# A change to a kernel

A Trainium2 kernel in Tile for eight cores. Each change is traced through the code before it is run; then its result is given, and at the end why.

## The inputs

From the reference program:

~~~python
D_MODEL = 1024
BATCH = 1
SEQ = 1024
DEPTH = 2
N_A = DEPTH // 2
N_B = DEPTH - N_A
HEAD_DIM = 64
MIX_WIDTH = D_MODEL
MEM_LEN = 256
MEM_HEADS = 4
MEM_WIDTH = MEM_HEADS * HEAD_DIM
MAIN_WIDTH = MIX_WIDTH - MEM_WIDTH
POOL_WINDOWS = (2, 4, 8, 16)
POOL_GROUPS = len(POOL_WINDOWS)
POOL_GROUP_DIM = MAIN_WIDTH // POOL_GROUPS
SWA_Q_HEADS = MAIN_WIDTH // HEAD_DIM
SWA_KV_HEADS = 4
SWA_GROUP = SWA_Q_HEADS // SWA_KV_HEADS
KV_WIDTH = 2 * SWA_KV_HEADS * HEAD_DIM
MEM_KV_WIDTH = 2 * MEM_WIDTH
WINDOW = 128
BLOCK = 128
D_FF = 4 * D_MODEL
EPS = 1e-6
kernel_name = "yoco_pool_swa_sink_hybrid"
_drawn_inputs = setup_float32
def setup_float32(seed: int = 0) -> dict:
    key = jax.random.key(0)
    ks = jax.random.split(key, 20)
    f32 = jnp.float32
    def nrm(k, shape, scale):
        return jax.random.normal(k, shape, f32) * scale
    def gain(k, shape):
        return 1.0 + 0.02 * jax.random.normal(k, shape, f32)
    return {
        "x": nrm(ks[0], (BATCH, SEQ, D_MODEL), 1.0),
        "mem": nrm(ks[1], (BATCH, MEM_LEN, D_MODEL), 1.0),
        "norm_mix": gain(ks[2], (DEPTH, D_MODEL)),
        "w_in": nrm(ks[3], (DEPTH, D_MODEL, MIX_WIDTH), D_MODEL ** -0.5),
        "pool_w": nrm(ks[4], (N_A, POOL_GROUPS, POOL_GROUP_DIM, POOL_GROUP_DIM), POOL_GROUP_DIM ** -0.5),
        "pool_scale": gain(ks[5], (N_A, MAIN_WIDTH)),
        "kv_norm": gain(ks[6], (D_MODEL,)),
        "w_kv": nrm(ks[7], (D_MODEL, KV_WIDTH), D_MODEL ** -0.5),
        "k_norm": gain(ks[8], (HEAD_DIM,)),
        "q_norm": gain(ks[9], (N_B, HEAD_DIM)),
        "sinks": nrm(ks[10], (N_B, SWA_Q_HEADS), 0.5),
        "mem_norm": gain(ks[11], (DEPTH, D_MODEL)),
        "w_mem_kv": nrm(ks[12], (DEPTH, D_MODEL, MEM_KV_WIDTH), D_MODEL ** -0.5),
        "mem_q_norm": gain(ks[13], (DEPTH, HEAD_DIM)),
        "mem_k_norm": gain(ks[14], (DEPTH, HEAD_DIM)),
        "w_out": nrm(ks[15], (DEPTH, MIX_WIDTH, D_MODEL), MIX_WIDTH ** -0.5),
        "norm_mlp": gain(ks[16], (DEPTH, D_MODEL)),
        "w_up": nrm(ks[17], (DEPTH, D_MODEL, D_FF), D_MODEL ** -0.5),
        "w_down": nrm(ks[18], (DEPTH, D_FF, D_MODEL), D_FF ** -0.5),
    }
def setup_float32(seed=0):
    import zlib
    import numpy as np
    out = dict(_drawn_inputs(seed))
    spreads = {}
    factors = {'norm_mix': 3.985,
     'pool_scale': 4.198,
     'kv_norm': 8.0,
     'k_norm': 8.0,
     'q_norm': 8.0,
     'sinks': 200.0,
     'mem_norm': 8.0,
     'mem_q_norm': 8.0,
     'mem_k_norm': 8.0,
     'norm_mlp': 2.696}
    for name, (base, spread) in spreads.items():
        noise = np.random.default_rng([zlib.crc32(name.encode()), seed]).standard_normal(out[name].shape)
        drawn = base * np.exp(spread * noise) if base else spread * noise
        out[name] = __import__('jax').numpy.asarray(drawn.astype(out[name].dtype))
    for name, factor in factors.items():
        out[name] = (out[name] * factor).astype(out[name].dtype)
    return out
def setup_inputs():
    return {k: jnp.asarray(v).astype(jnp.bfloat16) for k, v in setup_float32(0).items()}
~~~

## The kernel

This version passes the check below. Parts that the changes do not touch are left out, as marked.

~~~python
from contextlib import ExitStack
from concourse import bass, mybir
from concourse.libnrt import PhysicalAddress
from concourse.replica_groups import get_dma_mask_from_physical, logical_to_physical_core_id
F32 = mybir.dt.float32
F16 = mybir.dt.float16
BF = mybir.dt.bfloat16
ACT = mybir.ActivationFunctionType
OP = mybir.AluOpType
AX = mybir.AxisListType
EPS = 1e-6
NEG = -1.0e30
# ... lines 13 to 23 left out
def _body(tc, ins, outs, es):
    nc = tc.nc
    pe, dve, act, gp, sp = nc.tensor, nc.vector, nc.scalar, nc.gpsimd, nc.sync
    out = outs[0]
    cst = es.enter_context(tc.sbuf_pool(name="cst", bufs=1))
    wts = es.enter_context(tc.sbuf_pool(name="wts", bufs=1))
    per = es.enter_context(tc.sbuf_pool(name="per", bufs=1))
    wk = es.enter_context(tc.sbuf_pool(name="wk", bufs=2))
    ps = es.enter_context(tc.psum_pool(name="ps", bufs=2))
    def mm_ps(name):
        return ps.tile([128, 512], F32, name=name, tag="mm", bufs=6)
    def at_ps(name):
        return ps.tile([128, 512], F32, name=name, tag="mm", bufs=6)
    def tr_ps(name):
        return ps.tile([128, 8, 128], F16, name=name, tag="tr", bufs=2)
    pid = nc.partition_id()
# ... lines 40 to 48 stand in the diff
    wmk = [wts.tile([128, 8, 2, 128], BF, name="wmk0", tag="wmk0"), wts.tile([128, 8, 2, 128], BF, name="wmk1")]
    wo = [wts.tile([128, 4, 1024], BF, name="wo0", tag="wo"), None]
    wb = wts.tile([128, 4, 384], BF, name="wb")
    grow = cst.tile([32, 128], BF, name="grow")
    grow2 = cst.tile([70, 128], BF, name="grow2")
    G_MIX, G_MEM = (0, 8), (16, 24)
    G_MLP, G_KV, G_PS, G_MQ, G_MK, G_Q, G_K = (32, 40), 48, 56, 96, 98, 100, 101
# ... lines 56 to 69 stand in the diff
    gp.iota(par[:], [[0, 4], [1, 2]], base=0, channel_multiplier=0, allow_small_or_imprecise_dtypes=True)
    idc = cst.tile([128, 2], F32, name="idc")
    eps = cst.tile([128, 1], F32, name="eps")
    gp.memset(eps[:], EPS)
    ident = cst.tile([128, 128], F16, name="ident")
    gp.memset(ident[:], 1.0)
    gp.affine_select(out=ident[:], in_=ident[:], pattern=[[-1, 128]], compare_op=OP.is_equal, fill=0.0,
                     base=0, channel_multiplier=1)
    identb = cst.tile([128, 128], BF, name="identb")
    gp.tensor_copy(out=identb[:], in_=ident[:])
    gp.tensor_copy(out=idc[:, 0:1], in_=ids[:, bass.ds(pid, 1)])
    gp.tensor_copy(out=idc[:, 1:2], in_=par[:].rearrange("p a b -> p (a b)")[:, bass.ds(pid, 1)])
# ... lines 82 to 86 left out
    gp.dma_start(out=grow2[64:66, 0:64], in_=ins["mem_q_norm"][:, :])
    gp.dma_start(out=grow2[66:68, 0:64], in_=ins["mem_k_norm"][:, :])
    gp.dma_start(out=grow2[68:69, 0:64], in_=ins["q_norm"][:, :])
    gp.dma_start(out=grow2[69:70, 0:64], in_=ins["k_norm"][:].rearrange("(a c) -> a c", a=1))
    gp.dma_start(out=grow2[24:27, :], in_=ins["pool_scale"][0].rearrange("(c p) -> c p", p=128))
    gp.dma_start(out=grow2[0:16, :], in_=ins["norm_mlp"][:, :].rearrange("l (c p) -> (l c) p", p=128))
    gp.dma_start(out=grow2[16:24, :], in_=ins["kv_norm"][:].rearrange("(c p) -> c p", p=128))
    sink_raw = cst.tile([128, 6], BF, name="sink_raw")
    gp.dma_start(out=sink_raw[:], in_=ins["sinks"][0:1, :].to_broadcast([128, 6]))
# ... lines 96 to 99 left out
    gate = []
    def after(d, ins, why):
        tc.add_manual_dep(d.ins, ins.ins.name,
                          mybir.DependencyInfo(mybir.DependencyClass.Sync, mybir.DependencyReason.DATA), reason=why)
    def load(out_, in_):
        depth = ahead[0]
        d = sp.dma_start(out=out_, in_=in_)
        inflight.append(d)
        if gate:
            after(d, gate.pop(), "an exchange goes first")
        if len(inflight) > depth:
            after(d, inflight[-1 - depth], "bounded queue ahead of the exchanges")
# ... lines 112 to 123 left out
    def load_pair_cols(dst, src):
        v = src.rearrange("(c p) n -> p c n", p=128)
        for a in range(2):
            load(dst[:, :, a, :], v[:, :, bass.ds(t_ * 128 + 256 * a, 128)])
    def load_wo(l):
# ... lines 129 to 131 left out
        if l == 0:
            load(wo[l][:, 0:3, :], v[bass.ds(t_ * 384, 384), :].rearrange("(c p) n -> p c n", p=128))
        else:
            for a in range(2):
                load(wo[l][64 * a:64 * a + 64, 0:3, :], v[bass.ds(t_ * 384 + 192 * a, 192), :].rearrange("(c p) n -> p c n", p=64))
        load(wo[l][:, 3, :], v[bass.ds(t_ * 128 + 768, 128), :])
    wu = [[None] * 8, [None] * 8]
    wd = [[None] * 8, [None] * 8]
    def load_up(l, rng=range(8)):
        v = ins["w_up"][l].rearrange("(c p) n -> p c n", p=128)
        for i in rng:
# ... lines 143 to 152 stand in the diff
    load(wb[:, 0, 0:192], pw[0, 0:128, :])
    load(wb[0:64, 1, 0:192], pw[0, 128:192, :])
    load(wb[64:128, 2, 192:384], pw[1, 0:64, :])
# ... lines 156 to 162 stand in the diff
        i = slot[0]
        slot[0] += 1
        for arm in tc.SwitchCoreId([mybir.EngineType.Pool], n=128):
            L = arm.logical
            tgt = logical_to_physical_core_id(L - L % 8 + step(L % 8))
            pa = PhysicalAddress.from_phys(tgt)
            m = get_dma_mask_from_physical(arm.pa.phys, tgt)
            coll[0].remote_dma(dst, src, remote_sem=coll[0].sems[i], pid=pa.pnc, routing_id=pa.rid,
                          dma_engine_mask=m)
            inv = next(r for r in range(8) if step(r) == L % 8)
# ... lines 173 to 178 stand in the diff
        for arm in tc.SwitchCoreId([mybir.EngineType.Pool], n=128):
            L = arm.logical
            base, r = L - L % 8, L % 8
            tgt = logical_to_physical_core_id(base)
            pa = PhysicalAddress.from_phys(tgt)
            if r >= 2 and r % 2 == n:
                hs = slice(512 * n, 512 * n + 512)
                coll[0].remote_dma(gat[b][:, r // 2 - 1, hs], src[:, hs], remote_sem=coll[0].sems[i], pid=pa.pnc,
                                   routing_id=pa.rid, dma_engine_mask=get_dma_mask_from_physical(arm.pa.phys, tgt))
            if r == 0:
                tot = sum(get_dma_mask_from_physical(logical_to_physical_core_id(base + q), tgt).bit_count()
                          for q in range(2 + n, 8, 2))
                coll[0].wait_inc(coll[0].sems[i], tot, acquire=[gat[b][:, :, 512 * n:512 * n + 512]], expected_ns=2000)
# ... lines 192 to 205 left out
    def gb(base, n=128, cnt=8):
        return gcol(base, cnt).unsqueeze(2).to_broadcast([128, cnt, n])
    def small(name, n=1):
        return wk.tile([128, n], F32, name=name, tag=name, bufs=4)
    uid = [0]
    def keep(n=1):
        uid[0] += 1
        return cst.tile([128, n], F32, name=f"k{uid[0]}")
    class Stats:
# ... lines 215 to 225 left out
        def close(self, whole=False):
# ... lines 227 to 233 left out
        def need(self, *keys):
            n, ln = self.n, self.t["ln"]
            for key in keys:
                t = self.t[key] = keep()
                if key == "rs":
                    act.activation(out=t[0:n, :], in_=ln[0:n, :], func=ACT.Exp, scale=-0.5)
                elif key == "rs2":
                    act.activation(out=t[0:n, :], in_=ln[0:n, :], func=ACT.Exp, scale=-1.0)
                elif key == "nhl":
                    dve.tensor_scalar(out=t[0:n, :], in0=ln[0:n, :], scalar1=-0.5, scalar2=None, op0=OP.mult)
# ... lines 244 to 250 stand in the diff
    class Transposer:
        def __init__(self, src, n, idn):
            self.src, self.n, self.idn, self.tp = src, n, idn, [None, None]
        def pe(self, hf):
            n = self.n
            tp = self.tp[hf] = ps.tile([128, 4, 128], self.src.dtype, name="tp", tag="tr", bufs=2)
# ... lines 257 to 259 left out
        def evac(self, hf, dst, g0):
# ... lines 261 to 265 left out
    class KeyNorm:
        def __init__(self, kps, sts, col, dst):
            self.kps, self.sts, self.col, self.dst, self.n = kps, sts, col, dst, 128 * len(sts)
        def square(self):
            self.sq = wk.tile([128, 256], BF, name="ksq", tag="ksq")
            act.activation(out=self.sq[:, 0:self.n], in_=self.kps, func=ACT.Square)
        def mean(self):
            self.mp = mm_ps("ms_ps")
            for i, st in enumerate(self.sts):
                sl = slice(128 * i, 128 * i + 128)
                pe.matmul(self.mp[:, sl], bdo[:], self.sq[:, sl], start=True, stop=False)
                pe.matmul(self.mp[:, sl], onesb[:], st.t["dg"][:], start=False, stop=True)
        def rsqrt(self):
            n = self.n
            self.rk = wk.tile([128, 256], F32, name="rk", tag="rk")
            act.activation(out=self.rk[:, 0:n], in_=self.mp[:, 0:n], func=ACT.Ln)
            act.activation(out=self.rk[:, 0:n], in_=self.rk[:, 0:n], func=ACT.Exp, scale=-0.5)
        def apply(self):
            for a in range(2):
                pr = slice(64 * a, 64 * a + 64)
                dve.scalar_tensor_tensor(out=self.dst[pr, a, :], in0=self.kps[pr], scalar=kg[pr, self.col:self.col + 1],
                                         in1=self.rk[pr, 0:self.n], op0=OP.mult, op1=OP.mult)
    def halves(ap):
        return ap.rearrange("p (x y) -> p x y", y=64)[:, ::3, :]
    class Queries:
# ... lines 291 to 294 left out
        def square(self):
            n = 128 * self.nt
            self.sq = wk.tile([128, 512], BF, name="qsq", tag="qsq")
            act.activation(out=self.sq[:, 0:n], in_=self.qps[:, 0:n], func=ACT.Square)
        def mean(self):
            n = 128 * self.nt
            self.sp = mm_ps("st_ps")
            pe.matmul(self.sp[:, 0:n], bdo[:], self.sq[:, 0:n], start=True, stop=False)
            pe.matmul(self.sp[:, 0:n], onesb[:], self.st.t["dg"][:].unsqueeze(1).to_broadcast([128, self.nt, 128]),
                      start=False, stop=True)
        def rsqrt(self):
            n = 128 * self.nt
            self.rq = wk.tile([128, 512], F32, name="rq", tag="zr")
            act.activation(out=self.rq[:, 0:n], in_=self.sp[:, 0:n], func=ACT.Ln)
            act.activation(out=self.rq[:, 0:n], in_=self.rq[:, 0:n], func=ACT.Exp, scale=-0.5)
        def apply(self):
            n = 128 * self.nt
            self.qT = wk.tile([128, 512], F16, name="qT", tag="qT", bufs=3)
            dve.tensor_tensor(out=self.qT[:, 0:n], in0=self.qps[:, 0:n], in1=self.rq[:, 0:n], op=OP.mult)
    class Unit:
        def finish_p(self, other=None):
            dve.reciprocal(out=self.sm[:], in_=self.sm[:])
            for a, eng in ((1, other or dve), (0, dve)):
                eng.tensor_scalar(out=self.e[:, a, 0:256], in0=self.e[:, a, 0:256], scalar1=self.sm[:, a:a + 1],
                                  scalar2=None, op0=OP.mult)
        def turn(self):
            self.tp = ps.tile([128, 4, 128], F16, name="ptp", tag="tr", bufs=2)
            for a in range(2):
                for c in range(2):
                    pe.transpose(self.tp[:, 2 * a + c, :], self.e[:, a, 128 * c:128 * c + 128], ident[:])
        def turn_evac(self):
            self.pT = wk.tile([128, 4, 128], F16, name="pT", tag="pT", bufs=3)
            act.copy(out=self.pT[:], in_=self.tp[:])
        def pv(self):
            self.o = mm_ps("o_ps")
            for k in range(4):
                a, c = k // 2, k % 2
                pe.matmul(self.o[:, 0:128], self.values(c, a), self.pT[:, k, :], start=(k == 0), stop=(k == 3))
        def out(self):
            dve.tensor_copy(out=self.dst, in_=self.o[:, 0:128])
    class MemUnit(Unit):
        def __init__(self, l, q, tile_, dst):
            self.l, self.q, self.t, self.dst = l, q, tile_, dst
        def values(self, c, a):
            return mvp[self.l][:, c, 128 * a:128 * a + 128]
        def scores(self):
            self.s = mm_ps("s_ps")
            pe.matmul(self.s[:], self.q.qT[:, 128 * self.t:128 * self.t + 128],
                      mkp[self.l][:].rearrange("p a m -> p (a m)"), start=True, stop=True)
        def logits(self):
            self.s3 = self.s[:].rearrange("p (a m) -> p a m", a=2)
            self.nb = small("mnb", 2)
            dve.tensor_reduce(out=self.nb[:], in_=self.s3, axis=AX.X, op=OP.max, negate=True)
        def exps(self):
            self.e = wk.tile([128, 2, 260], F16, name="se", tag="se", bufs=3)
            self.sm = small("ssm", 2)
            for a in range(2):
                act.activation(out=self.e[:, a, 0:256], in_=self.s3[:, a, :], func=ACT.Exp, bias=self.nb[:, a:a + 1],
                               accum_out=self.sm[:, a:a + 1])
    sbt = [per.tile([128, 2, 260], F32, name=f"sbt{i}", tag=f"sb{i}") for i in range(3)]
    class SwaUnit(Unit):
# ... lines 356 to 367 stand in the diff
            self.ng = small("sng", 2)
            for a in range(2):
                dve.tensor_tensor_reduce(out=sb[:, a, 0:256].rearrange("p (k m) -> p k m", k=2), in0=s4[:, a],
                                         in1=bias[:, 2 * self.i + a], scale=-1.0,
                                         scalar=nsink[:, 3 * a + self.i:3 * a + self.i + 1],
                                         op0=OP.add, op1=OP.min, accum_out=self.ng[:, a:a + 1])
        def exps(self):
            sb = sbt[self.i]
            self.e = wk.tile([128, 2, 260], F16, name="se", tag="se", bufs=3)
            self.sm = small("ssm", 2)
            for a in range(2):
                act.activation(out=self.e[:, a, 0:257], in_=sb[:, a, 0:257], func=ACT.Exp, scale=-1.0,
                               bias=self.ng[:, a:a + 1], accum_out=self.sm[:, a:a + 1])
    h = [per.tile([128, 1024], F32, name=f"h{b}") for b in range(2)]
    h16 = [per.tile([128, 1024], F16, name=f"hh{b}") for b in range(2)]
    zT = [per.tile([128, 16, 128], BF, name=f"zT{b}", tag=f"z{b}") for b in range(2)]
    xT_ = [per.tile([128, 8, 128], F16, name=f"xTa{b}") for b in range(2)]
# ... lines 385 to 391 stand in the diff
        def mms(n, k0):
            if k0 == 0:
                p[n] = mm_ps("po")
            for k in range(k0, min(k0 + per_step, nk)):
                pe.matmul(p[n][:], lfn(k), rfn(k, n), start=(k == 0), stop=(k == nk - 1))
            if k0 + per_step >= nk:
# ... lines 398 to 403 stand in the diff
                if late is None or late == "pool":
                    add()
                else:
                    late.append(add)
        return [lambda n=n, k0=k0: mms(n, k0) for n in range(2) for k0 in range(0, nk, per_step)]
# ... lines 409 to 414 stand in the diff
                             (3000, 1500)[l], per_step=per_step, late=late)
    mst = {}
    def mlp_in_steps(l, b):
        st, tr = Stats(), Transposer(h16[b], 128, ident)
        def turn(n):
            tr.pe(n)
            tr.evac(n, xT_[b], G_MLP[l])
            st.half(h16[b], n)
# ... lines 423 to 429 left out
    def up_steps(l, b):
        z = [None]
        def step(i, m):
# ... lines 433 to 437 left out
            if m == 3:
                zr = wk.tile([128, 512], F32, name="zr", tag="zr")
                act.activation(out=zr[:], in_=z[0][:], func=ACT.Relu)
                dve.tensor_tensor(out=zT[b][:, 4 * i:4 * i + 4, :].rearrange("p m t -> p (m t)"),
                                  in0=zr[:], in1=z[0][:], op=OP.mult)
# ... lines 443 to 449 stand in the diff
            f()
    def weave(main, fills):
        for i, f in enumerate(main):
            f()
            run(fills.get(i, []))
    hones = cst.tile([128, 2], BF, name="hones")
    gp.memset(hones[:], 0.0)
    gp.memset(hones[0:64, 0:1], 1.0 / 64)
    gp.memset(hones[64:128, 1:2], 1.0 / 64)
    bdo = cst.tile([128, 128], BF, name="bdo")
    gp.memset(bdo[:], 0.0)
    gp.memset(bdo[0:64, 0:64], 1.0 / 64)
    gp.memset(bdo[64:128, 64:128], 1.0 / 64)
    onesb = cst.tile([128, 128], BF, name="onesb")
    gp.memset(onesb[:], 1.0)
    mkp = [per.tile([128, 2, 256], F16, name=f"mkp{l}") for l in range(2)]
    mvp = [per.tile([128, 2, 256], F16, name=f"mvp{l}") for l in range(2)]
    for z in (mkp[0], mvp[0]):
        gp.memset(z[:], 0.0)
# ... lines 469 to 478 stand in the diff
    def mem_T(l, c):
        tr = Transposer(mem_sb[c], 128, identb)
        for hf in range(2):
            tr.pe(hf)
            tr.evac(hf, memT[l][:, :, 128 * c:128 * c + 128], G_MEM[l])
    def mem_kv_steps(l):
        kn = [None]
        def k():
            kp = mm_ps("mk_ps")
            proj_T(kp[:, 0:256], lambda c: wmk[l][:, c, 0, :], memT[l], slice(0, 256))
            kn[0] = KeyNorm(kp[:, 0:256], mem_st, l, mkp[l])
            kn[0].square()
        def v(mc):
            vp = mm_ps("mv_ps")
            for c in range(8):
                pe.matmul(vp[:, 0:128], memT[l][:, c, 128 * mc:128 * mc + 128], wmk[l][:, c, 1, :],
                          start=(c == 0), stop=(c == 7))
            act.activation(out=halves(mvp[l][:, mc, :]), in_=vp[:, 0:128].rearrange("p (a y) -> p a y", a=2),
                           func=ACT.Copy, scale=mem_st[mc]["rs"])
# ... lines 498 to 501 left out
    def x_T(src, n, st, dst):
        tr = Transposer(src, n, identb)
        for hf in range(2):
            tr.pe(hf)
            tr.evac(hf, dst, G_MIX[0])
    def in_proj0(dst, xT, n, st):
        up = mm_ps("u_ps")
        for c in range(8):
            pe.matmul(up[0:n, 0:384], xT[:, c, :], wi[0][:, c, :], start=(c == 0), stop=(c == 7))
        act.activation(out=dst[:], in_=up[0:n, 0:384], func=ACT.Copy, scale=st["rs"])
# ... lines 512 to 530 stand in the diff
        for oc, ks in enumerate(((0, 1), (0, 1, 2, 3), (2, 3))):
            for i, k in enumerate(ks):
                pe.matmul(mx[:, 128 * oc:128 * oc + 128], wb[:, k, 128 * oc:128 * oc + 128], dT[:, k, :],
                          start=(i == 0), stop=(i == len(ks) - 1))
        dve.tensor_tensor(out=aT_[b][:, 0:3, :], in0=mx[:, 0:384].rearrange("p (c t) -> p c t", c=3),
                          in1=gb(G_PS, 128, 3), op=OP.mult)
    def build_bias():
        btmp = wk.tile([128, 512], F32, name="btmp", tag="zr")
# ... lines 539 to 554 left out
    fm = cst.tile([128, 1], F32, name="fm")
    sfac = cst.tile([128, 1], F32, name="sfac")
    wj = cst.tile([128, 2], F32, name="wj")
    wm = cst.tile([128, 4], F32, name="wm")
    rwj = cst.tile([128, 2], F32, name="rwj")
    rz = cst.tile([128, 2], F32, name="rz")
    tmp2 = cst.tile([128, 48], F32, name="tmp2")
    band_t = wk.tile([128, 256], F32, name="band_t", tag="zr")
    dio = iot[:]
    iot2 = wk.tile([128, 128], F32, name="iot2", tag="zr")
    bands = (band_t[:, 0:128], band_t[:, 128:256])
    fz = cst.tile([128, 1], F32, name="fz")
# ... lines 567 to 574 stand in the diff
    dve.tensor_scalar(out=fz[:], in0=ng0[:], scalar1=-1.0, scalar2=1.0, op0=OP.mult, op1=OP.add)
    dve.tensor_scalar(out=fm[:], in0=ng0[:], scalar1=-NEG, scalar2=NEG, op0=OP.mult, op1=OP.add)
    dve.tensor_scalar(out=sfac[:], in0=tf[:], scalar1=15.0 / 16, scalar2=-1.0, op0=OP.mult, op1=OP.add)
# ... lines 578 to 594 stand in the diff
    def band_consts():
        for j in range(2):
            dve.scalar_tensor_tensor(out=bands[j], in0=dio, scalar=wj[:, j:j + 1], in1=ge0[:], op0=OP.is_lt, op1=OP.mult)
            dve.scalar_tensor_tensor(out=pow1[:, j, :], in0=bands[j], scalar=rwj[:, j:j + 1], in1=ident[:],
                                     op0=OP.mult, op1=OP.subtract)
    def band_edge():
        dve.reciprocal(out=cnt, in_=cnt)
        dve.tensor_copy(out=pow0[:, :, 16:128], in_=pow1[:, :, 16:128])
# ... lines 603 to 612 stand in the diff
    pe.transpose(gt_ps[:, 0:32], grow[:], identb[0:32, 0:32])
    dve.tensor_copy(out=gc1[:], in_=gt_ps[:, 0:32])
    for c in range(2):
        mem_T(0, c)
        x_T(xs[1 - c], 128, xst[1 - c], xT_[1 - c])
    for c in range(2):
        mem_st[c].full(mem_sb[c])
        mem_st[c].close(True)
        mem_st[c].need("rs", "dg")
# ... lines 622 to 628 stand in the diff
    mk = mem_kv_steps(0)
    mk[0]()
    band_consts()
    for b in (1, 0):
        q0[b] = Queries(1, xst[b])
        q0[b].proj(0, lambda c: wq[0][:, c, :], xT_[b])
        q0[b].square()
    mk[2]()
    gain_tables()
    mk[4]()
    for b in (1, 0):
        q0[b].mean()
        q0[b].rsqrt()
        q0[b].apply()
    m0 = {b: MemUnit(0, q0[b], 0, aT_[b][:, 3, :]) for b in (1, 0)}
# ... lines 644 to 649 stand in the diff
    m0[1].exps()
# ... lines 651 to 657 stand in the diff
    pool_d(1)
    m0[0].exps()
    m0[1].pv()
    m0[1].out()
    pool_mx(1)
    pool_d(0)
    m0[0].finish_p()
    m0[0].turn()
    m0[0].turn_evac()
    adds = []
# ... lines 668 to 675 left out
    gate.extend([sent["o", 1, 1]] * 2)
    load_up(0, range(4, 8))
    load_down(0)
    mi = mlp_in_steps(0, 1)
    mi[0]()
    op0[1]()
    mi[1]()
    mi[2]()
    mi[3]()
# ... lines 685 to 708 stand in the diff
            self.tr.pe(n)
            self.tr.evac(n, xK_[self.b], G_KV)
        def square(self, n):
            self.st.half(h16[self.b], n)
        def close(self):
            self.st.close()
            self.st.need("dg")
        def xT(self, n):
            self.tr.evac(n, xT_[self.b], G_MIX[1])
# ... lines 718 to 722 left out
        def v(self):
            self.vp = mm_ps("v_ps")
            for c in range(8):
                pe.matmul(self.vp[:, 0:128], xK_[self.b][:, c, :], wkv[:, c, 1, :], start=(c == 0), stop=(c == 7))
        def norm(self):
            self.kn.mean()
            self.kn.rsqrt()
        def apply(self):
            self.kn.apply()
# ... lines 732 to 739 stand in the diff
            j = (3, 0, 1, 2)[i]
# ... lines 741 to 841 stand in the diff
    final(0, 1)
    store(0)
~~~

## The check

Each version is built for the chip and then run in the instruction-level simulator with its race detector on. The run must end, and the outputs must be finite and agree with the reference within bounds. A version can fail by a data race, a semaphore race, a deadlock, NaN or inf, wrong values, a read of memory that it has not written, or a refusal by the build. The simulator fills memory that was never written with NaN and refuses most reads of bytes that still belong to an earlier tile. Tile gives a tile its slot at its first write; tiles of one tag take their slots in the order in which the code first writes them, while other ready work may be reordered; a deadlock over slots is found when the kernel is built.

## Change 1, to the kernel above

~~~diff
--- before.py
+++ after.py
@@ -40,9 +40,10 @@
     t_ = pid % 2
     g_ = pid // 2
     recvs = {(k, b, n): per.tile([128, 512], F16, name=f"rc_{k}{b}{n}") for k in "od" for b in (1, 0) for n in (0, 1)}
-    kvp = [per.tile([128, 512], F16, name=f"kvp{i}") for i in range(3)]
+    kvo = [per.tile([128, 512], F16, name=f"kvo{b}") for b in range(2)]
+    kvr = [per.tile([128, 512], F16, name=f"kvr{b}") for b in range(2)]
     gat = [per.tile([128, 3, 1024], BF, name=f"gat{b}") for b in range(2)]
-    NX = 21
+    NX = 22
     slot = [0]
     wi = [wts.tile([128, 8, 384], BF, name="wi0", tag="wi"), None]
     wq = [wts.tile([128, 8, 128], BF, name="wq0", tag="wq"), None]
@@ -56,14 +57,15 @@
     act.dma_start(out=grow[0:16, :], in_=ins["norm_mix"][:, :].rearrange("l (c p) -> (l c) p", p=128))
     act.dma_start(out=grow[16:32, :], in_=ins["mem_norm"][:, :].rearrange("l (c p) -> (l c) p", p=128))
     xs = [per.tile([128, 1024], BF, name=f"x{b}", tag=f"xk{b}") for b in range(2)]
-    xh = per.tile([16, 1024], BF, name="xh", tag="fin0")
+    xh = per.tile([32, 1024], BF, name="xh", tag="fin0")
     mem_sb = [per.tile([128, 1024], BF, name=f"mem{c}", tag=f"sb{c}") for c in range(2)]
     x = ins["x"]
     for c in range(2):
         act.dma_start(out=mem_sb[c][:], in_=ins["mem"][0, 128 * c:128 * c + 128, :])
     for b in (1, 0):
-        sp.dma_start(out=xs[b][:], in_=x[0, bass.ds(g_ * 256 + 128 * b, 128), :])
-    sp.dma_start(out=xh[:], in_=x[0, bass.ds((g_ * 256 + 1008) % 1024, 16), :])
+        sp.dma_start(out=xs[b][:], in_=x[0, bass.ds(g_ * 128 + 512 * (1 - b), 128), :])
+    sp.dma_start(out=xh[0:16, :], in_=x[0, bass.ds((g_ * 128 + 1008) % 1024, 16), :])
+    sp.dma_start(out=xh[16:32, :], in_=x[0, bass.ds(g_ * 128 + 496, 16), :])
     ids = cst.tile([128, 8], F32, name="ids")
     gp.iota(ids[:], [[1, 8]], base=0, channel_multiplier=0, allow_small_or_imprecise_dtypes=True)
     par = cst.tile([128, 4, 2], F32, name="par")
@@ -143,10 +145,10 @@
             wu[l][i] = wts.tile([128, 8, 256], BF, name=f"wu{l}_{i}", tag=f"wu{i}")
             load(wu[l][i][:], v[:, :, 256 * i:256 * i + 256])
     def load_down(l):
-        v = ins["w_down"][l].rearrange("(i c p) n -> i p c n", p=128, c=2)
+        v = ins["w_down"][l].rearrange("(i c p) (a n) -> a i p c n", p=128, c=4, a=2)
         for i in range(8):
-            wd[l][i] = wts.tile([128, 2, 1024], BF, name=f"wd{l}_{i}", tag=f"wd{i}")
-            load(wd[l][i][:], v[i])
+            wd[l][i] = wts.tile([128, 4, 512], BF, name=f"wd{l}_{i}", tag=f"wd{i}")
+            load(wd[l][i][:], v[i // 4, i % 4])
     load_pair_cols(wmk[0], ins["w_mem_kv"][0])
     load_wi(0)
     pw = ins["pool_w"][0]
@@ -156,7 +158,6 @@
     load(wb[:, 3, 192:384], pw[1, 64:192, :])
     load_wo(0)
     ahead[0] = 2
-    load_pair_cols(wmk[1], ins["w_mem_kv"][1])
     load_up(0, range(4))
     coll = []
     def xchg(dst, src, step, exp_ns=1500):
@@ -173,6 +174,23 @@
             frm = logical_to_physical_core_id(L - L % 8 + inv)
             coll[0].wait_inc(coll[0].sems[i], get_dma_mask_from_physical(frm, arm.pa.phys).bit_count(), acquire=[dst],
                         expected_ns=exp_ns)
+    def kv_send(b):
+        i = slot[0]
+        slot[0] += 1
+        for arm in tc.SwitchCoreId([mybir.EngineType.Pool], n=128):
+            L = arm.logical
+            base, r = L - L % 8, L % 8
+            if b == 1 or r < 6:
+                tgt = logical_to_physical_core_id(base + (r + 2) % 8)
+                pa = PhysicalAddress.from_phys(tgt)
+                dst = kvr[1] if b == 1 and r < 6 else kvr[0]
+                coll[0].remote_dma(dst[:], kvo[b][:], remote_sem=coll[0].sems[i], pid=pa.pnc, routing_id=pa.rid,
+                                   dma_engine_mask=get_dma_mask_from_physical(arm.pa.phys, tgt))
+            if b == 1 or r >= 2:
+                frm = logical_to_physical_core_id(base + (r + 6) % 8)
+                dst = kvr[1] if b == 1 and r >= 2 else kvr[0]
+                coll[0].wait_inc(coll[0].sems[i], get_dma_mask_from_physical(frm, arm.pa.phys).bit_count(),
+                                 acquire=[dst[:]], expected_ns=3000)
     def gather(b, n, src):
         i = slot[0]
         slot[0] += 1
@@ -244,7 +262,7 @@
                 elif key == "dg":
                     et = small("et")
                     dve.tensor_scalar(out=et[:], in0=self.t["ms"][:], scalar1=EPS, scalar2=EPS, op0=OP.add, op1=OP.mult)
-                    t = self.t[key] = wk.tile([128, 128], BF, name="dg", tag="dg", bufs=4)
+                    t = self.t[key] = wk.tile([128, 128], BF, name="dg", tag="dg", bufs=6)
                     dve.tensor_scalar(out=t[:], in0=ident[:], scalar1=et[:], scalar2=None, op0=OP.mult)
         def __getitem__(self, key):
             return self.t[key][0:self.n, :]
@@ -356,12 +374,15 @@
         def __init__(self, b, i, q, dst):
             self.b, self.i, self.q, self.dst = b, i, q, dst
         def values(self, c, a):
-            return kvp[self.b + c][:, 256 + 128 * a:384 + 128 * a]
+            return (kvr, kvo)[c][self.b][:, 256 + 128 * a:384 + 128 * a]
         def scores(self):
             self.s = mm_ps("s_ps")
-            for k in (1, 0) if self.b == 1 else (0, 1):
-                pe.matmul(self.s[:, 256 * k:256 * k + 256], self.q.qT[:, 128 * self.i:128 * self.i + 128],
-                          kvp[self.b + k][:, 0:256], start=True, stop=True)
+            b, qT = self.b, self.q.qT[:, 128 * self.i:128 * self.i + 128]
+            pe.matmul(self.s[:, 256:512], qT, kvo[b][:, 0:256], start=True, stop=True)
+            pe.matmul(self.s[:, 0:256], qT, kvr[b][:, 0:256], start=True, stop=(b == 0))
+            if b == 1:
+                pe.matmul(self.s[:, 0:256], onesb[0:1, :], fmr[:].unsqueeze(1).to_broadcast([1, 2, 128]),
+                          start=False, stop=True)
         def logits(self):
             s4 = self.s[:].rearrange("p (k a m) -> p a k m", k=2, a=2)
             sb = sbt[self.i]
@@ -385,7 +406,7 @@
     xK_ = [per.tile([128, 8, 128], F16, name=f"xTk{b}", tag=f"xk{b}") for b in range(2)]
     aT_ = [per.tile([128, 4, 128], F16, name=f"aT{b}") for b in range(2)]
     HS = (slice(0, 512), slice(512, 1024))
-    sent = {}
+    sent, read = {}, {}
     def partial_steps(b, nk, lfn, rfn, key, base, exp_ns, scale=None, per_step=2, late=None):
         part = wk.tile([128, 1024], F16, name="part", tag="part")
         p = [None, None]
@@ -398,6 +419,8 @@
                 hs = HS[n]
                 ev = act.activation(out=part[:, hs], in_=p[n][:], func=ACT.Copy, scale=1.0 if scale is None else scale())
                 sent[key, b, n] = ev
+                if key == "o" and (b, 0) in read:
+                    after(ev, read[b, n], "the peer may write the receive buffer again")
                 xchg(recvs[key, b, n][:], part[:, hs], lambda r: r ^ 1, exp_ns)
                 add = lambda: (gp if late == "pool" else dve).tensor_tensor(out=h[b][:, hs], in0=base[:, hs],
                                                                             in1=part[:, hs], op=OP.add)
@@ -409,6 +432,9 @@
     def sum16(b, key, n):
         dve.tensor_tensor(out=h16[b][:, HS[n]], in0=h[b][:, HS[n]], in1=recvs[key, b, n][:], op=OP.add)
     def sum32(b, key, n):
+        if key == "d":
+            read[b, n] = gp.tensor_tensor(out=h[b][:, HS[n]], in0=h[b][:, HS[n]], in1=recvs[key, b, n][:], op=OP.add)
+            return
         gp.tensor_tensor(out=h[b][:, HS[n]], in0=h[b][:, HS[n]], in1=recvs[key, b, n][:], op=OP.add)
     def out_steps(l, b, base, per_step=2, late=None):
         return partial_steps(b, 4, lambda k: aT_[b][:, k, :], lambda k, n: wo[l][:, k, 512 * n:512 * n + 512], "o", base,
@@ -443,7 +469,7 @@
         return [lambda i=i, m=m: step(i, m) for i in range(4) for m in range(4)]
     def down_steps(l, b, late=None):
         return partial_steps(b, 16, lambda k: zT[b][:, k, :],
-                             lambda k, n: wd[l][k // 2][:, k % 2, 512 * n:512 * n + 512], "d", h[b], (2500, 1500)[l],
+                             lambda k, n: wd[l][4 * n + k // 4][:, k % 4, :], "d", h[b], (2500, 1500)[l],
                              scale=lambda: mst[b]["rs2"], late=late)
     def run(steps):
         for f in steps:
@@ -469,10 +495,10 @@
     memT = [per.tile([128, 8, 256], F16, name=f"memT{l}", tag=f"mT{l}") for l in range(2)]
     mem_st = [Stats(), Stats()]
     xst = [Stats(), Stats()]
-    sth = Stats(16)
-    xhT = per.tile([128, 8, 16], F16, name="xhT")
+    sth = Stats(32)
+    xhT = per.tile([128, 8, 32], F16, name="xhT")
     u = [per.tile([128, 384], F16, name=f"u{b}") for b in range(2)]
-    uh = per.tile([16, 384], F16, name="uh")
+    uh = per.tile([32, 384], F16, name="uh")
     q0 = {}
     nsink = cst.tile([128, 6], F32, name="nsink")
     bias = cst.tile([128, 6, 2, 128], F32, name="bias")
@@ -512,19 +538,15 @@
     dT_, mx_ = {}, {}
     def pool_d(b):
         d = mm_ps("d_ps")
-        own = (pow0, pow1)[b]
+        own, prev = ((pow1, ppr1), (pow0, ppr0))[b]
         spec = ((0, 0, 0, 1), (128, 1, 0, 2), (384, 2, 1, 1))
         for col, ck, j0, nj in spec:
             dst = d[:, col:col + 128 * nj]
             pe.matmul(dst, u[b][:, 128 * ck:128 * ck + 128],
                       own[:, j0:j0 + nj, :].rearrange("p j t -> p (j t)"), start=True, stop=False)
-            if b == 1:
-                pe.matmul(dst, u[0][:, 128 * ck:128 * ck + 128],
-                          ppr1[:, j0:j0 + nj, :].rearrange("p j t -> p (j t)"), start=False, stop=True)
-            else:
-                pe.matmul(dst, uh[:, 128 * ck:128 * ck + 128],
-                          ppr0[:, j0:j0 + nj, :].rearrange("p j t -> p (j t)"), start=False, stop=True)
-        dT_[b] = wk.tile([128, 4, 128], F16, name="dT", tag="dT")
+            pe.matmul(dst, uh[:, 128 * ck:128 * ck + 128],
+                      prev[:, j0:j0 + nj, :].rearrange("p j t -> p (j t)"), start=False, stop=True)
+        dT_[b] = wk.tile([128, 4, 128], F16, name="dT", tag="pT", bufs=3)
         act.copy(out=dT_[b][:].rearrange("p s t -> p (s t)"), in_=d[:])
     def pool_mx(b):
         mx, dT = mm_ps("mx_ps"), dT_[b]
@@ -567,8 +589,9 @@
     cnt = tmp2[:, 0:32].rearrange("p (j t) -> p j t", j=2)
     pow1 = cst.tile([128, 2, 128], F16, name="pow1")
     pow0 = cst.tile([128, 2, 128], F16, name="pow0")
-    ppr1 = cst.tile([128, 2, 128], F16, name="ppr1")
-    ppr0 = cst.tile([16, 2, 128], F16, name="ppr0")
+    ppr1 = cst.tile([32, 2, 128], F16, name="ppr1")
+    ppr0 = cst.tile([32, 2, 128], F16, name="ppr0")
+    fmr = cst.tile([1, 128], BF, name="fmr")
     dve.tensor_copy(out=idf[:], in_=idc[:, 0:1])
     dve.tensor_copy(out=tf[:], in_=idc[:, 1:2])
     dve.tensor_scalar(out=ng0[:], in0=idf[:], scalar1=2.0, scalar2=None, op0=OP.is_ge)
@@ -578,17 +601,20 @@
     for j in range(2):
         dve.tensor_scalar(out=wj[:, j:j + 1], in0=tf[:], scalar1=6.0 * (j + 1), scalar2=2.0 * (j + 1),
                           op0=OP.mult, op1=OP.add)
-    dve.tensor_scalar(out=wm[:, 0:2], in0=wj[:], scalar1=-128.0, scalar2=None, op0=OP.add)
+    dve.tensor_scalar(out=wm[:, 0:2], in0=wj[:], scalar1=-32.0, scalar2=None, op0=OP.add)
     dve.tensor_scalar(out=wm[:, 2:4], in0=wj[:], scalar1=-16.0, scalar2=None, op0=OP.add)
     dve.reciprocal(out=rwj[:], in_=wj[:])
     dve.tensor_scalar(out=rz[:], in0=rwj[:], scalar1=ng0[:], scalar2=None, op0=OP.mult)
+    gp.memset(ppr0[:], 0.0)
+    gp.memset(fmr[:], 1.0)
+    gp.tensor_scalar(out=fmr[:], in0=fmr[:], scalar1=fm[0:1, :], scalar2=None, op0=OP.mult)
     ge0 = iot2
     gp.tensor_scalar(out=ge0[:], in0=dio, scalar1=0.0, scalar2=None, op0=OP.is_ge)
     for j in range(2):
         w1 = wj[:, j:j + 1]
-        gp.tensor_scalar(out=ppr1[:, j, :], in0=dio, scalar1=wm[:, j:j + 1], scalar2=rwj[:, j:j + 1],
+        gp.tensor_scalar(out=ppr1[:, j, :], in0=dio[0:32], scalar1=wm[0:32, j:j + 1], scalar2=rwj[0:32, j:j + 1],
                          op0=OP.is_lt, op1=OP.mult)
-        gp.tensor_scalar(out=ppr0[:, j, :], in0=dio[0:16], scalar1=wm[0:16, 2 + j:3 + j],
+        gp.tensor_scalar(out=ppr0[0:16, j, :], in0=dio[0:16], scalar1=wm[0:16, 2 + j:3 + j],
                          scalar2=rz[0:16, j:j + 1], op0=OP.is_lt, op1=OP.mult)
         gp.tensor_scalar(out=cnt[:, j], in0=tok1[:], scalar1=w1, scalar2=w1, op0=OP.min, op1=OP.subtract)
         gp.tensor_scalar(out=cnt[:, j], in0=cnt[:, j], scalar1=fz[:], scalar2=w1, op0=OP.mult, op1=OP.add)
@@ -603,10 +629,10 @@
         for j in range(2):
             dve.tensor_tensor(out=cnt[:, j], in0=cnt[:, j], in1=bands[j][:, 0:16], op=OP.mult)
             dve.tensor_tensor(out=pow0[:, j, 0:16], in0=cnt[:, j], in1=ident[:, 0:16], op=OP.subtract)
-    for z in (*gat, mkp[1], mvp[1]):
+    for z in (*gat, mkp[1], mvp[1], *kvr, *kvo):
         gp.memset(z[:], 0.0)
     coll.append(es.enter_context(tc.collective(
-        replica_groups=[list(range(8))], shared_outs=[*[r[:] for r in recvs.values()], kvp[0][:], *[q[:] for q in gat]],
+        replica_groups=[list(range(8))], shared_outs=[*[r[:] for r in recvs.values()], *[q[:] for q in kvr], *[q[:] for q in gat]],
         sems=NX)))
     es.enter_context(tc.manual_schedule(engines={mybir.EngineType.PE, mybir.EngineType.DVE, mybir.EngineType.Activation}))
     gt_ps = ps.tile([128, 128], BF, name="gt_ps", tag="tr", bufs=2)
@@ -622,7 +648,7 @@
         xst[1 - c].full(xs[1 - c])
         xst[1 - c].close(True)
         xst[1 - c].need("rs", "dg")
-    x_T(xh, 16, sth, xhT)
+    x_T(xh, 32, sth, xhT)
     sth.full(xh)
     sth.close(True)
     sth.need("rs")
@@ -644,6 +670,7 @@
     mk[1]()
     mk[3]()
     in_proj0(u[1], xT_[1], 128, xst[1])
+    in_proj0(uh, xhT, 32, sth)
     m0[1].scores()
     m0[0].scores()
     m0[1].logits()
@@ -651,7 +678,6 @@
     band_edge()
     m0[0].logits()
     in_proj0(u[0], xT_[0], 128, xst[0])
-    in_proj0(uh, xhT, 16, sth)
     m0[1].finish_p()
     m0[1].turn()
     m0[1].turn_evac()
@@ -685,24 +711,22 @@
     run(adds[2:])
     mi[4]()
     mi, mk = mlp_in_steps(0, 0), mem_kv_steps(1)
-    weave(up_steps(0, 1), {0: mi[0:1], 2: mi[1:3], 5: mi[3:], 6: [lambda: mem_T(1, 0)], 8: [lambda: mem_T(1, 1)],
-                           10: mk[0:1], 12: mk[1:2], 13: mk[2:3], 14: mk[3:4], 15: mk[4:]})
-    def late_consts():
-        dve.tensor_scalar(out=nsink[:], in0=sink_raw[:], scalar1=-1.0, scalar2=None, op0=OP.mult)
-        for z in (kvp[1], kvp[2]):
-            dve.memset(z[:], 0.0)
-        for i in range(3):
-            dve.tensor_copy(out=sbt[i][:, :, 256], in_=nsink[:].rearrange("p (a i) -> p i a", a=2)[:, i])
-    weave(up_steps(0, 0), {4: [late_consts], 8: [build_bias]})
     wkv = wts.tile([128, 8, 2, 128], BF, name="wkv", tag="wmk0")
     ahead[0] = 4
     load_pair_cols(wkv, ins["w_kv"])
     load_wi(1)
+    load_pair_cols(wmk[1], ins["w_mem_kv"][1])
     ahead[0] = 2
+    weave(up_steps(0, 1), {0: mi[0:1], 2: mi[1:3], 5: mi[3:], 8: [lambda: mem_T(1, 0)], 10: [lambda: mem_T(1, 1)]})
+    def late_consts():
+        dve.tensor_scalar(out=nsink[:], in0=sink_raw[:], scalar1=-1.0, scalar2=None, op0=OP.mult)
+        for i in range(3):
+            dve.tensor_copy(out=sbt[i][:, :, 256], in_=nsink[:].rearrange("p (a i) -> p i a", a=2)[:, i])
+    weave(down_steps(0, 1), {2: [late_consts], 4: [build_bias]})
     st1, q1 = [Stats(), Stats()], {}
     class Front:
         def __init__(self, b):
-            self.b, self.st, self.tr, self.dst = b, st1[b], Transposer(h16[b], 128, ident), kvp[b + 1]
+            self.b, self.st, self.tr, self.dst = b, st1[b], Transposer(h16[b], 128, ident), kvo[b]
         def sum(self, n):
             sum16(self.b, "d", n)
         def turn(self, n):
@@ -732,8 +756,7 @@
             self.st.need("rs")
             act.activation(out=halves(self.dst[:, 256:512]), in_=self.vp[:, 0:128].rearrange("p (a y) -> p a y", a=2),
                            func=ACT.Copy, scale=self.st["rs"])
-            if self.b == 1:
-                xchg(kvp[0][:], self.dst[:], lambda r: (r + 2) % 8, 3000)
+            kv_send(self.b)
         def q(self, i):
             if i == 0:
                 self.qs = Queries(4, self.st)
@@ -741,101 +764,86 @@
             self.qs.proj(j, (lambda c: wi[1][:, c, 128 * j:128 * j + 128]) if j < 3 else (lambda c: wq[1][:, c, :]),
                          xT_[self.b])
     F1, F0 = Front(1), Front(0)
-    def load_wo1():
-        gate.extend([sent["d", 1, 0]] * 3)
-        load_wo(1)
-    weave(down_steps(0, 1), {7: [load_wo1], 12: [lambda: F1.sum(0)], 14: [lambda: F1.turn(0), lambda: F1.xT(0), lambda: F1.square(0)]})
-    gate.extend([sent["d", 1, 1]] * 2)
+    weave(up_steps(0, 0), {4: [lambda: F1.sum(0)], 6: [lambda: F1.turn(0), lambda: F1.xT(0), lambda: F1.square(0)],
+                           9: [lambda: F1.sum(1)], 10: [lambda: F1.turn(1), lambda: F1.square(1), F1.close, lambda: F1.xT(1)],
+                           13: [F1.k], 14: [F1.v], 15: [F1.norm]})
+    load_wo(1)
     load_up(1)
+    m1 = {b: MemUnit(1, None, 3, aT_[b][:, 3, :]) for b in (1, 0)}
+    ua = [m1[1]] + [SwaUnit(1, i, None, aT_[1][:, i, :]) for i in range(3)]
+    ub = [m1[0]] + [SwaUnit(0, i, None, aT_[0][:, i, :]) for i in range(3)]
+    def set_q(units, qs):
+        for w in units:
+            w.q = qs
+    def parts(units, k):
+        n, fs = len(units), []
+        if k + 1 < n:
+            fs.append(units[k + 1].scores)
+        if 0 <= k < n:
+            fs += [units[k].logits, units[k].exps]
+        if 0 <= k - 1 < n:
+            fs.append(units[k - 1].finish_p)
+        if 0 <= k - 3 < n:
+            fs.append(units[k - 3].out)
+        if 0 <= k - 1 < n:
+            fs += [units[k - 1].turn, units[k - 1].turn_evac]
+        if 0 <= k - 2 < n:
+            fs.append(units[k - 2].pv)
+        return fs
     adds = []
     weave(down_steps(0, 0, adds), {
-        3: [lambda: F1.sum(1)], 5: [lambda: F1.turn(1), lambda: F1.square(1), F1.close, lambda: F1.xT(1)],
-        7: [F1.k], 8: [lambda: adds[0](), F1.v], 10: [F1.norm], 12: [F1.apply, lambda: F0.sum(0)],
-        14: [lambda: F0.turn(0), lambda: F0.square(0)]})
-    gate.extend([sent["d", 0, 1]] * 2)
+        0: [F1.apply, lambda: F1.q(0)], 1: [lambda: F1.q(1), mk[0]], 2: [lambda: F1.q(2)], 3: [lambda: F1.q(3), lambda: F1.qs.square()],
+        4: [mk[1], mk[2]], 5: [lambda: F1.qs.mean(), lambda: F1.qs.rsqrt(), mk[3]], 6: [lambda: F1.qs.apply(), mk[4]],
+        7: [lambda: set_q(ua, F1.qs)], 8: [*parts(ua, -1), lambda: sum32(1, "d", 0), lambda: sum32(1, "d", 1)], 9: parts(ua, 0),
+        11: [lambda: adds[0]()], 12: parts(ua, 1), 14: [lambda: F0.sum(0)], 15: [lambda: F0.turn(0), lambda: F0.square(0)]})
     load_down(1)
-    for i in range(4):
-        F1.q(i)
-    q1[1] = F1.qs
-    q1[1].square()
+    a1, a0 = [], []
+    o1, o0 = out_steps(1, 1, h[1], 4, a1), out_steps(1, 0, h[0], 4, a0)
     F0.xT(0)
+    run(parts(ua, 2))
     adds[1]()
+    run(parts(ua, 3))
     F0.sum(1)
     F0.square(1)
     F0.turn(1)
-    q1[1].mean()
+    run(parts(ua, 4))
     F0.k()
     F0.close()
+    F0.xT(1)
+    F0.v()
+    run(parts(ua, 5))
     F0.norm()
-    q1[1].rsqrt()
-    q1[1].apply()
-    m1 = {b: MemUnit(1, None, 3, aT_[b][:, 3, :]) for b in (1, 0)}
-    m1[1].q = q1[1]
-    m1[1].scores()
-    F0.v()
+    run(parts(ua, 6))
     F0.apply()
-    m1[1].logits()
-    F0.xT(1)
-    m1[1].exps()
-    units = [SwaUnit(1, i, q1[1], aT_[1][:, i, :]) for i in range(3)] + [m1[0]] + \
-            [SwaUnit(0, i, None, aT_[0][:, i, :]) for i in range(3)]
-    a1, a0 = [], []
-    o1, o0 = out_steps(1, 1, h[1], 1, a1), out_steps(1, 0, h[0], 4, a0)
-    mi = mlp_in_steps(1, 1)
-    def q_finish():
-        F0.q(2)
-        F0.q(3)
-        F0.qs.square()
-    def q_norm():
-        m1[1].pv()
-        F0.qs.mean()
-        F0.qs.rsqrt()
-    def q_apply():
-        m1[1].out()
-        F0.qs.apply()
-        for w in units[3:]:
-            w.q = F0.qs
-    def first_mask():
-        gp.tensor_scalar(out=bias[:, :, 0], in0=bias[:, :, 0], scalar1=fm[:], scalar2=None, op0=OP.add)
-    def sums(b):
-        for n in range(2):
-            sum32(b, "d", n)
-    hooks = {(0, 1): [m1[1].finish_p, m1[1].turn, m1[1].turn_evac, q_finish], (1, 3): [q_norm, lambda: sums(1)],
-             (2, 1): [q_apply], (2, 3): [first_mask, lambda: units[3].scores()], (3, 3): [lambda: sums(0)],
-             (5, 3): o1[0:4], (6, 1): o1[4:8], (6, 3): [lambda: a1[0]()], (7, 0): [lambda: a1[1](), mi[0]],
-             (8, 0): [mi[1], mi[2]], (9, 0): [mi[3]], (9, 3): [mi[4]]}
-    units[0].scores()
+    run(o1)
     F0.q(0)
     F0.q(1)
-    n = len(units)
-    for k in range(n + 3):
-        if k + 1 < n and k != 2:
-            units[k + 1].scores()
-        run(hooks.get((k, 0), []))
-        if k < n:
-            units[k].logits()
-            units[k].exps()
-        run(hooks.get((k, 1), []))
-        if 0 <= k - 1 < n:
-            units[k - 1].finish_p(gp if k < 6 else dve)
-        if 0 <= k - 3 < n:
-            units[k - 3].out()
-        if 0 <= k - 1 < n:
-            units[k - 1].turn()
-            units[k - 1].turn_evac()
-        if 0 <= k - 2 < n:
-            units[k - 2].pv()
-        run(hooks.get((k, 3), []))
+    sum32(0, "d", 0)
+    sum32(0, "d", 1)
+    F0.q(2)
+    F0.q(3)
+    F0.qs.square()
+    run(a1)
+    F0.qs.mean()
+    F0.qs.rsqrt()
+    F0.qs.apply()
+    set_q(ub, F0.qs)
+    mi = mlp_in_steps(1, 1)
+    run(parts(ub, -1))
+    run(mi[0:2])
+    run(parts(ub, 0))
+    run(mi[2:])
+    mi = mlp_in_steps(1, 0)
+    weave(up_steps(1, 1), {2: parts(ub, 1), 6: parts(ub, 2), 10: parts(ub, 3), 13: parts(ub, 4), 15: parts(ub, 5)})
+    weave(down_steps(1, 1), {1: parts(ub, 6), 2: o0[0:1], 4: o0[1:2], 6: a0, 10: mi[0:1], 11: mi[1:2], 14: mi[2:3], 15: mi[3:]})
     fin = [per.tile([128, 1024], BF, name=f"fin{b}", tag=f"mT{b}") for b in range(2)]
     def final(b, n):
         dve.tensor_tensor(out=fin[b][:, HS[n]], in0=h[b][:, HS[n]], in1=recvs["d", b, n][:], op=OP.add)
         gather(b, n, fin[b])
     def store(b):
-        sp.dma_start(out=out[0, 128 * b:128 * b + 128, :], in_=fin[b][:])
-        sp.dma_start(out=out[0, 256:1024, :].rearrange("(g b p) d -> b p g d", b=2, p=128)[b], in_=gat[b][:])
-    mi = mlp_in_steps(1, 0)
-    weave(up_steps(1, 1), {1: o0[0:1], 3: o0[1:2], 6: a0, 10: mi[0:1], 11: mi[1:2], 14: mi[2:3], 15: mi[3:]})
-    run(down_steps(1, 1))
+        r0 = 512 * (1 - b)
+        sp.dma_start(out=out[0, r0:r0 + 128, :], in_=fin[b][:])
+        sp.dma_start(out=out[0, r0 + 128:r0 + 512, :].rearrange("(g p) d -> p g d", p=128), in_=gat[b][:])
     weave(up_steps(1, 0), {2: [lambda: final(1, 0)], 8: [lambda: final(1, 1)]})
     store(1)
     weave(down_steps(1, 0), {13: [lambda: final(0, 0)]})
~~~

### Trace

1. The diff in order.
 - kvp becomes kvo[2]/kvr[2]; NX goes 21→22; xh has 32 rows with two halos; x rows are interleaved.
 - load_down uses c=4, a=2; the wmk[1] load moves.
 - kv_send is new; dg gets bufs=6.
 - SwaUnit reads kvr/kvo and adds an fmr mask matmul.
 - `read` and a manual dependency are added; down_steps is reindexed.
 - sth, xhT and uh have 32 rows; pool_d uses uh for both blocks; dT moves to tag pT.
 - ppr0, ppr1, fmr and wm change; kvr and kvo are memset; shared_outs changes.
 - in_proj0(uh) moves up; the schedule from layer 0's MLP onward is rewritten; store has new rows.

2. Blocks. `g_ * 128 + 512 * (1 - b)` makes b=1 block g and b=0 block g+4. The store uses r0=0 for b=1 and 512 for b=0: fin goes to r0..r0+127, and gat slot r//2-1 for g=1..3 goes to r0+128·g. The rows match.

3. Halo. Rows 0:16 hold tokens (128g-16) mod 1024, and rows 16:32 hold 512+128g-16. For ppr1, row p=16..31 stands at position p-32, so its distance is t-p+32, and `dio < w-32` says distance < w, reading dio as t-p as the old w-128 form implies. Could rows 0..15 leak? At p=15, t=0 the distance is 17, above the largest w (t_=1, j=1: 12+4=16). No leak. ppr0 is memset to zero, then rows 0:16 are written with w-16; rows 16:32 stay zero. At g=0 rz=0 removes the wrapped halo. pow0 carries the first-token counts and now serves b=1, the block holding token 0. K=32 operands start at partition 0, and each group in the d bank closes before the next start.

4. uh first read. x_T(xh,32) and sth.need("rs") precede `in_proj0(uh, xhT, 32, sth)`, which now precedes pool_d(1), its new first reader. The old place, before m0[1].finish_p, would also have preceded it. Both halo DMAs write xh, so all 32 rows are filled.

5. KV ring. kv_send(1): r=0..5 send to r+2 into kvr[1]; r=6,7 send to 0,1 into kvr[0]. Receivers: r≥2 acquire kvr[1], r=0,1 acquire kvr[0]. That gives block 4 its predecessor, block 3. kv_send(0): r<6 send into kvr[0] of r+2; r≥2 wait. Every wait has exactly one sender and counts bits from the same (frm, self) mask. Can the ring deadlock? In each arm the send comes before the wait. Slots: 16 pair exchanges + 2 + 4 gathers = 22 = NX, so no semaphore is shared.

6. kvr[1] on r=0,1 gets no remote data. Is it unwritten? `for z in (*gat, mkp[1], mvp[1], *kvr, *kvo): gp.memset` writes it, before `tc.collective` exposes it, as gat is exposed. kvo's zero halves come from the same loop and precede the KeyNorm writes.

7. Mask. fm = 1e30·ng0 - 1e30, so 0 or -1e30; fmr is a one-partition bf16 row holding it. For b=1, s[:,256:512] is a closed group; the kvr matmul with start clears the bank's bits but not the data, as the PSUM page of the Trainium skill states, and sets bits on columns 0:256. The fmr matmul, K=1, both operands bf16, start=False, then adds there. The broadcast [1,2,128] covers 256 columns. The result is at least about -2e30 with the bias, finite; the exponent gives 0. The other half survives. The removed first_mask has its replacement only on b=1, which alone needs it. build_bias is left out; nothing printed makes it depend on the removed step.

8. w_down. Rows (i c p) with c=4: k=4i+c is row block k, as before with 2i+c. Tile 4n+k//4 holds half n, loaded from v[n, k//4]. Trips: k=0,n=0 → tile 0, c 0; k=9,n=0 → tile 2, c 1; k=15,n=1 → tile 7, c 3. Bytes per tile: 4·512 = 2·1024 elements. Equal.

9. Space: kv +1024, dg +512, xhT +256, fmr +256, dT -2048 bytes per partition: net 0.

10. dg lifetime. Tiles in order: four from mem_st and xst, then F1, F0: six. Layer 1's mk means now run in down_steps(0,0), after F1.close writes the fifth. With bufs=6 mem_st's tiles are not displaced. The MLP's visible need is rs2.

11. pT ring of 3: m0[1] pT, dT(1), then dT(0) after m0[1].pv, then m0[0]'s pT reuses the first, whose reader pv is already issued. No cycle. Unit pipelines hold two pT at once.

12. PSUM mm, six slots, worst in down_steps(0,0): po, qps, mk_ps, then a value, ms or st tile: five at most, each temporary evacuated within its fill. po0 is long-lived while later tiles come and go; a strict rotation would catch on it, but Tile takes slots from a free pool. Tag tr: F0's tp is held across parts(ua,4), which takes one more tile: two of two, and the evacuation of the newer one is issued in that same part.

13. Receive reuse. Layer 1's d writes the buffers that sum32(b,"d") reads. `after(ev, read[b, n], ...)` holds this core's layer 1 o evacuation until that read; the peer needs both o halves before its d. Is read set first? sum32(1,..) is in fill 8, run(o1) later; sum32(0,..) precedes o0. Layer 0 sees read empty. sum16 reads feed o through h16. The o buffers' sum32 sits in left-out lines; its code is unchanged.

14. Data order. F1.sum(0) at up fill 4 follows down_steps(0,1), whose add is immediate. adds[0] at fill 11 precedes F0.sum(0) at 14; adds[1] precedes F0.sum(1). sum32(1) follows both F1.sum calls, and a1 follows sum32(1). a0 is filled at fills 2 and 4 and run at 6, before mi[0] at 10. set_q at 7 precedes scores at 8. parts(ub,6) writes the last aT_[0] at fill 1, before o0 at 2. xT_[0] is rewritten by F0.xT only after up_steps(0,0), and by mlp_in(1,0) after F0.q.

15. Tag reuse. sbt takes mem_sb's slots in down_steps(0,1), after mem_T(1,·) at up fills 8 and 10. fin1 takes memT[1]'s slot after mk[3]. zr: F1's rq spans fills 5 to 6 with no other zr user. part: o1, o0, then d(1,1) first written at step 7; o1's add and send precede. wkv, wi[1] and wmk[1] load before their readers, and wu1/wd1 loads wait only on earlier PE reads, so the sp queue does not cycle. The removed gates only bounded loads.

16. Forecast: no fault found. The riskiest new access is the peer's second d write into recvs, closed by `after(ev, read[b, n], ...)`; next is kvr[1] on the first pair, closed by the memset. The remaining doubt is slots and Pool ordering under the rewritten schedule. A pass is expected.

Verdict before the run: it passes the check (chance of passing: 75 in 100).

### Result

The version passed the check.

## Why change 1 passed

A near version failed with a data race:

~~~text
concourse.bass_interp.WorkerRaceCondition: Worker process crashed during simulation: 1 (exit code 1), 3 (exit code 1), 4 (exit code 1), 6 (exit code 1), 7 (exit code 1), 8 (exit code 1)
Worker 1 raised bass_rust.RaceCondition: Multi-core race on rc_d10_120: prior op issued by core 0, current op issued by core 1 (detected on core 0)
WRITE(rc_d10_120) without proper synchronization with prior op READ(rc_d10_120) which is core 0 Pool instruction #60, but this WRITE is only synchronized with core 0 Pool instructions through #59.
[cut]
~~~

From that version to this one:

~~~diff
--- before.py
+++ after.py
@@ -407,5 +407,5 @@
     aT_ = [per.tile([128, 4, 128], F16, name=f"aT{b}") for b in range(2)]
     HS = (slice(0, 512), slice(512, 1024))
-    sent = {}
+    sent, read = {}, {}
     def partial_steps(b, nk, lfn, rfn, key, base, exp_ns, scale=None, per_step=2, late=None):
         part = wk.tile([128, 1024], F16, name="part", tag="part")
@@ -420,4 +420,6 @@
                 ev = act.activation(out=part[:, hs], in_=p[n][:], func=ACT.Copy, scale=1.0 if scale is None else scale())
                 sent[key, b, n] = ev
+                if key == "o" and (b, 0) in read:
+                    after(ev, read[b, n], "the peer may write the receive buffer again")
                 xchg(recvs[key, b, n][:], part[:, hs], lambda r: r ^ 1, exp_ns)
                 add = lambda: (gp if late == "pool" else dve).tensor_tensor(out=h[b][:, hs], in0=base[:, hs],
@@ -431,4 +433,7 @@
         dve.tensor_tensor(out=h16[b][:, HS[n]], in0=h[b][:, HS[n]], in1=recvs[key, b, n][:], op=OP.add)
     def sum32(b, key, n):
+        if key == "d":
+            read[b, n] = gp.tensor_tensor(out=h[b][:, HS[n]], in0=h[b][:, HS[n]], in1=recvs[key, b, n][:], op=OP.add)
+            return
         gp.tensor_tensor(out=h[b][:, HS[n]], in0=h[b][:, HS[n]], in1=recvs[key, b, n][:], op=OP.add)
     def out_steps(l, b, base, per_step=2, late=None):
~~~

The weakest point is the second use of `recvs["d", b, n]`. The peer's layer 1 push lands in the buffer that Pool's `sum32(b, "d", n)` reads.

The near version lacks the `read` lines, and its message names this buffer: core 1 writes `rc_d10_120`, and nothing orders that write after core 0's Pool instruction #60, which reads it; the order reaches only #59. #60 is likely `sum32(1, "d", 0)`. The layer 1 `o` evacuation reads matmul results, so it needed nothing from that read; the late add that does need `h[b]` comes after the send.

The repair is `after(ev, read[b, n], ...)`, a Sync dependency. The `o` half leaves only after the read ends; the peer's MLP needs both halves, so its `d` push follows both reads.

In the kernel before the change, `sums(1)` ran in hook `(1, 3)`, before the `finish_p(gp if k < 6 else dve)` calls of `k` 2 and 3. Those later Pool results fed `aT_[1]` and so the sends, which likely carried the order (not run). The rewrite calls `finish_p` without `gp`, so it runs on `dve`.

The rule comes from the message and code: a remote write must be ordered after the receiver's last read. Race-free is the simulator's finding; a chip run is not run.

The trace in hindsight. Step 13 decided it, naming `after(ev, read[b, n], ...)` and the need for both halves.

Step 15 is false: "wu1/wd1 loads wait only on earlier PE reads". `load` also has `after(d, inflight[-1 - depth], ...)`, so they wait on an earlier load too.

Step 5 answers the deadlock question with "the send comes before the wait"; the order is true but not the reason, since `wait_inc` only declares a count and holds no engine.

Steps 12 and 13 rest partly on left-out lines: the `mk` list and the `o` buffers' `sum32`. The pass settles the doubt over slots and Pool ordering for the simulator.

To carry over. When a schedule rewrite moves compute off Pool, check for each receive buffer used twice that the receiver's last read, or a later result of the same engine, reaches, through a dependency, the message that lets the peer send again.
